# A change to a kernel

A Trainium2 kernel in Tile. Each change is traced through the code before it is run; then its result is given, and at the end why.

## The inputs

From the reference program:

~~~python
D_MODEL = 1024
BATCH = 1
SEQ = 256
DEPTH = 2
MLSTM_HEADS = 4
MLSTM_HEAD_DIM = D_MODEL // MLSTM_HEADS
MLSTM_WIDTH = MLSTM_HEADS * MLSTM_HEAD_DIM
MLSTM_CHUNK = 64
QK_CONV_WIDTH = 4
CONV_WIDTH = D_MODEL
SHORT_CONV_K = 3
D_FF = 3584
N_EXPERTS = 8
TOP_K = 2
N_DENSE = (DEPTH + 1) // 2
N_MOE = DEPTH // 2
ALPHA = (2 * DEPTH) ** 0.25
BETA = (8 * DEPTH) ** -0.25
LN_EPS = 1e-5
SPLIT_SIZES = (2 * MLSTM_WIDTH, MLSTM_WIDTH, MLSTM_WIDTH, MLSTM_HEADS, MLSTM_HEADS,
               CONV_WIDTH, CONV_WIDTH, CONV_WIDTH, D_MODEL, D_MODEL)
PROJ_WIDTH = sum(SPLIT_SIZES)
kernel_name = 'hybrid_mlstm_shortconv_moe_deepnorm'
_drawn_inputs = setup_inputs
def setup_inputs(seed: int = 0) -> dict:
    key = jax.random.key(seed)
    ks = jax.random.split(key, 20)
    f32 = jnp.float32
    nrm = lambda k, shape, scale: jax.random.normal(k, shape, f32) * scale
    D, H, W, Wc = D_MODEL, MLSTM_HEADS, MLSTM_WIDTH, CONV_WIDTH
    b_gates = jnp.concatenate(
        [nrm(ks[5], (DEPTH, H), 0.1),
         jnp.linspace(3.0, 6.0, H, dtype=f32)[None, :] + nrm(ks[6], (DEPTH, H), 0.1)], axis=-1)
    return {
        'x': nrm(ks[0], (BATCH, SEQ, D), 1.0),
        'c': nrm(ks[1], (BATCH, D), 1.0),
        'w_ada': nrm(ks[2], (DEPTH, D, 6 * D), 0.5 * D ** -0.5),
        'b_ada': nrm(ks[3], (DEPTH, 6 * D), 0.02),
        'w_in': nrm(ks[4], (DEPTH, D, PROJ_WIDTH), D ** -0.5),
        'b_gates': b_gates,
        'conv_qk': nrm(ks[7], (DEPTH, QK_CONV_WIDTH, 2 * W), QK_CONV_WIDTH ** -0.5),
        'hn_gain': 1.0 + nrm(ks[8], (DEPTH, W), 0.05),
        'conv_short': nrm(ks[9], (DEPTH, SHORT_CONV_K, Wc), SHORT_CONV_K ** -0.5),
        'w_out': nrm(ks[10], (DEPTH, D, D), BETA * D ** -0.5),
        'ln_g': 1.0 + nrm(ks[11], (DEPTH, 2, D), 0.05),
        'ln_b': nrm(ks[12], (DEPTH, 2, D), 0.02),
        'dense_w13': nrm(ks[13], (N_DENSE, D, 2 * D_FF), D ** -0.5),
        'dense_w2': nrm(ks[14], (N_DENSE, D_FF, D), BETA * D_FF ** -0.5),
        'w_router': nrm(ks[15], (N_MOE, D, N_EXPERTS), D ** -0.5),
        'moe_w13': nrm(ks[16], (N_MOE, N_EXPERTS, D, 2 * D_FF), D ** -0.5),
        'moe_w2': nrm(ks[17], (N_MOE, N_EXPERTS, D_FF, D), BETA * D_FF ** -0.5),
    }
def setup_inputs(seed=0):
    import zlib
    import numpy as np
    out = dict(_drawn_inputs(seed))
    spreads = {}
    factors = {'hn_gain': 3.098}
    for name, (base, spread) in spreads.items():
        noise = np.random.default_rng([zlib.crc32(name.encode()), seed]).standard_normal(out[name].shape)
        drawn = base * np.exp(spread * noise) if base else spread * noise
        out[name] = __import__('jax').numpy.asarray(drawn.astype(out[name].dtype))
    for name, factor in factors.items():
        out[name] = (out[name] * factor).astype(out[name].dtype)
    return out
~~~

## The kernel

This version passes the check below. Parts that the changes do not touch are left out, as marked.

~~~python
from collections import deque
from contextlib import ExitStack
import concourse.bass as bass
import concourse.tile as tile
from concourse import mybir
from concourse._compat import with_exitstack
from concourse.masks import make_identity
F32 = mybir.dt.float32
F32R = mybir.dt.float32r
BF = mybir.dt.bfloat16
I32 = mybir.dt.int32
AF = mybir.ActivationFunctionType
OP = mybir.AluOpType
AX = mybir.AxisListType
IN_ORDER = {mybir.EngineType.DVE, mybir.EngineType.Activation}
D = 1024
S = 256
H = 4
DH = 256
FF = 3584
NE = 8
KC = D // 128
STEPS = FF // 512
ALPHA = 4.0 ** 0.25
EPS = 1e-5
OFF = 1000.0
# ... lines 27 to 31 left out
LAST_STEPS = 2
NR = NE - 1
C_QK, C_V, C_O, C_IG, C_FG = 0, 2048, 3072, 4096, 4100
C_CB, C_CC, C_CX, C_GA, C_GB = 4104, 5128, 6152, 7176, 8200
SH_A, SC_A, G_A, SH_F, SC_F, G_F = range(6)
# ... lines 37 to 39 left out
def trunk(ctx: ExitStack, tc: tile.TileContext, x, c, w_ada, b_ada, w_in, w_gates, b_gates, conv_qk,
# ... lines 41 to 43 left out
    V, A, T, G = nc.vector, nc.scalar, nc.tensor, nc.gpsimd
    const = ctx.enter_context(tc.tile_pool(name="const", bufs=1))
    wts = ctx.enter_context(tc.tile_pool(name="wts", bufs=1))
    big = ctx.enter_context(tc.tile_pool(name="big", bufs=6))
    half = ctx.enter_context(tc.tile_pool(name="half", bufs=5))
    rows = ctx.enter_context(tc.tile_pool(name="rows", bufs=1))
    small = ctx.enter_context(tc.tile_pool(name="small", bufs=2))
    before_moe = ctx.enter_context(ExitStack())
    dense = before_moe.enter_context(tc.tile_pool(name="dense", bufs=1))
    psum = ctx.enter_context(tc.tile_pool(name="psum", bufs=8, space=bass.MemoryType.PSUM))
    def bank(shape=(128, 512), name="bank"):
        return psum.tile(list(shape), F32, tag="bank", name=name)
    def t8(name, dt=F32):
        return big.tile([128, KC, S], dt, tag="t8", name=name)
    def tok8(name, dt=F32):
        return big.tile([128, 2, D], dt, tag="t8", name=name)
    def h4(name, dt=F32, shape=(128, 4, S)):
        return half.tile(list(shape), dt, tag="h4", name=name)
    def bcast(src, n):
        return bass.AP(tensor=src.tensor, offset=src.offset, ap=[[0, 128], [1, n]])
    def split(hi, lo, src):
        A.copy(hi, src)
        V.tensor_tensor(lo, src, hi.bitcast(F32), op=OP.subtract)
# ... lines 67 to 73 left out
    ring("raw", [wts.tile([128, 2048], F32, name=f"raw{i}") for i in range(NRAW)])
# ... lines 75 to 83 left out
    def load(unit_):
        src, a = unit_[0:2]
        raw = turn("raw")
# ... lines 87 to 89 left out
    def convert(raw, later=False):
        a = raw.shape[1]
        hi = turn("hi").rearrange("p (a b) -> p a b", a=a)
        lo = turn("lo").rearrange("p (a b) -> p a b", a=a)
# ... lines 94 to 101 left out
    using = []
    def fits():
        live = [x[2] for x in loaded] + [x[3] for x in made if x[3]] + using
# ... lines 105 to 107 left out
        loaded.extend((h, unit_[2], loads[0]) for h in halves(load(unit_)))
# ... lines 109 to 115 left out
        V.tensor_tensor(lo, raw, hi.bitcast(F32), op=OP.subtract)
        return hi, lo, None, None
    def convert_ahead(n, least=0):
        while sum(x[0] is not None for x in made) < n or len(made) < least:
            load_ahead(1)
            if not loaded:
                break
            raw, kind, i = loaded.popleft()
            hl = (None, None) if kind == "plain" else convert(raw)
            made.append((*hl, None, None) if kind == "split" else (*hl, raw, i))
    def state():
        return [list(q) for q in (plan, loaded, made)], {k: t[0] for k, t in turns.items()}, loads[0]
    def restore(st):
        for q, old in zip((plan, loaded, made), st[0]):
            q.clear()
            q.extend(old)
        for k, n in st[1].items():
# ... lines 133 to 146 stand in the diff
        return [hl for _ in range(2) for hl in unit()]
    def cols(w, group, kind="split"):
        return [(w[:, group * 2 + kh, :], 4, kind) for kh in range(2)]
    def rows_of(w, u0, n=2, kind="split"):
        return [(w[:, u0 + u, :], 2, kind) for u in range(n)]
    def units_of(w):
        return w.rearrange("u p n -> p u n")
    def kview(w):
        return w.rearrange("(c p) n -> p c n", p=128)
    ident = const.tile([128, 128], F32, name="ident")
    make_identity(nc, ident)
    both = const.tile([128, 64], F32, name="both")
    V.tensor_tensor(both, ident[:, 0:64], ident[:, 64:128], op=OP.add)
    ones = const.tile([128, 128], F32, name="ones")
# ... lines 161 to 171 left out
        for d, src in srcs:
            nc.scalar.dma_start(r[d], src)
        pt = bank()
# ... lines 175 to 201 left out
    def ada_acc(l, s, hf, accs=None):
        c0 = s * D + hf * 512
        acc = accs or [dense.tile([128, 512], F32, tag=f"acc{i}", bufs=2 - i, name=f"acc{i}") for i in range(2)]
        for jh in range(2):
            raw = load((wada[l][:, (s * 2 + hf) * 2 + jh, :], 4))
# ... lines 207 to 216 left out
    def ada_col(l, s, dst, plus, hf, accs=None):
        acc = ada_acc(l, s, hf, accs)
# ... lines 219 to 227 left out
    def ada_row(l, s, dst, hf):
# ... lines 229 to 231 left out
        acc, = ada_acc(l, s, hf)
# ... lines 233 to 247 left out
        dst = small.tile([128, 8], F32, tag="adac", bufs=4, name="adac")
        tasks.extend([lambda hf=hf: ada_col(l, s, dst, plus, hf) for hf in range(2)])
        return dst
    def row_tasks(l, s):
        dst = (rows if s == G_F else dense).tile([128, D], F32, tag="g1", name="g1")
        tasks.extend([lambda hf=hf: ada_row(l, s, dst, hf) for hf in range(2)])
# ... lines 254 to 256 left out
        V.tensor_scalar(t, var, EPS, None, op0=OP.add)
        G.tensor_tensor(dst, t, neghalf, op=OP.pow)
# ... lines 259 to 267 left out
        def __init__(self, tb, y, xA, g1):
            self.tb, self.y, self.xA, self.g1 = tb, y, xA, g1
            self.r = h4("r", F32, (128, 2, 512))
            self.st = small.tile([128, 2, 6], F32, tag="st", name="st")
# ... lines 272 to 293 left out
        for tb in range(2):
# ... lines 295 to 301 left out
        V.tensor_tensor(Gc, g, sc1, op=OP.mult)
        V.tensor_tensor(Bc, b, sc1, op=OP.mult)
        V.tensor_tensor(Bc, Bc, sh, op=OP.add)
        return Gc, Bc
    def affine_tile(n, m):
        return small.tile([128, 512], F32, tag="hf", bufs=2, name="hf").rearrange("p (a b) -> p a b", a=n)[:, :, 0:m]
# ... lines 308 to 313 left out
        pt = bank((128, 4, 128))
        for cc in range(4):
# ... lines 316 to 320 left out
        for cc in range(4):
            ch = q * 4 + cc
            affine(t[:, cc], pt[:, cc], Gc[:, ch:ch + 1], Bc[:, ch:ch + 1], on_act)
        cs, s = slice(q * 4, q * 4 + 4), slice(tb * 128, tb * 128 + 128)
# ... lines 325 to 330 left out
        parts = list(unit())
# ... lines 332 to 358 left out
        for k2, (whi, wlo) in enumerate(unit()):
# ... lines 360 to 369 left out
        out_ = group_banks()
# ... lines 371 to 373 left out
    def passes(o, ahi, alo, whi, wlo, start, stop):
        T.matmul(o, ahi, whi, start=start, stop=False)
        T.matmul(o, alo, whi, start=False, stop=False)
        T.matmul(o, ahi, wlo, start=False, stop=stop)
    def proj_units(y, parts, k0, ahi, alo, start, stop):
        for tb in range(2):
# ... lines 380 to 395 left out
        for src, dst in ((slice(4, 8), slice(0, 4)), (slice(0, 4), slice(32, 36))):
# ... lines 397 to 409 left out
        A.activation(e, e, AF.Ln, bias=1.0)
        V.scalar_tensor_tensor(f, f, 0.0, e, op0=OP.min, op1=OP.subtract)
        V.tensor_tensor_scan(bb, ones[0:4, 0:1].to_broadcast([4, S]), f, 0.0, op0=OP.mult, op1=OP.add)
        V.tensor_tensor(r, r, bb, op=OP.subtract)
        V.tensor_tensor_scan(M, r, r, 0.0, op0=OP.max, op1=OP.max)
        V.tensor_tensor(e, bb, M, op=OP.add)
# ... lines 416 to 442 left out
        A.activation(W, W, AF.Exp, scale=-1.0)
        for d0 in (0, 256):
            G.affine_select(W[:, d0:d0 + 128], W[:, d0:d0 + 128], pattern=[[1, 128]], compare_op=OP.is_ge,
                            fill=0.0, base=0, channel_multiplier=-1)
        ps = bank()
# ... lines 448 to 456 left out
        for tb in range(2):
# ... lines 458 to 481 left out
        pt = bank((128, 2, S))
        for tb in range(2):
# ... lines 484 to 497 left out
        hi, lo = t8("h_hi", F32R), t8("h_lo", F32R)
# ... lines 499 to 541 left out
        lead[0] = AHEAD
# ... lines 543 to 615 left out
        lead[0] = 0
# ... lines 617 to 620 left out
        parts = two_units()
# ... lines 622 to 628 left out
    def ffn(norms, gb, Gc, Bc, l, g1):
        z = tok8("z")
        hi, lo = t8("h_hi", F32R), t8("h_lo", F32R)
        y = []
        def down(j, ghi, glo):
            if j == 0:
                y.extend([bank() for _ in range(2)] for _ in range(2))
            if j < STEPS - 1:
                for u in range(2):
                    for i, hl in enumerate(unit()):
                        proj_units(y, [hl], 2 * u + i, ghi, glo, j == 0 and u == 0 and i == 0, False)
            else:
                parts = two_units()
                convert_ahead(2)
                proj_units(y, parts, 0, ghi, glo, False, True)
        def up_tokens():
            s = h4("s", F32, (128, 2, 512))
            pas = {}
            def s_half(c0, tb, kh, parts):
# ... lines 648 to 650 left out
                for k in range(kh * 4, kh * 4 + 4):
                    whi, wlo = parts[k // 2]
# ... lines 653 to 661 left out
            ghi, glo = h4("g_hi", F32R), h4("g_lo", F32R)
# ... lines 663 to 673 left out
        for j in range(1, STEPS):
# ... lines 675 to 682 left out
            ghi, glo = h4("g_hi", F32R), h4("g_lo", F32R)
# ... lines 684 to 695 left out
    def moe(ctx, norms, gb, Gc, Bc, l, g1):
# ... lines 697 to 699 left out
        def h_out(tb, q, pt, on_act):
            for cc in range(4):
                ch = q * 4 + cc
# ... lines 703 to 712 left out
        for q in range(2):
            h_out(0, q, pts[q], True)
        ws = [next_half() for _ in range(2)]
        n1.out(z)
        before_moe.close()
        const = ctx.enter_context(tc.tile_pool(name="mconst", bufs=1))
        small = ctx.enter_context(tc.tile_pool(name="msmall", bufs=2))
        xgs = ctx.enter_context(tc.tile_pool(name="xgs", bufs=1))
        reorder("raw", [xgs.tile([128, 2048], F32, name=f"raw_moe{i}") for i in range(NRAW_MOE - NRAW - 1)]
# ... lines 722 to 734 stand in the diff
                        channel_multiplier=-1)
        ones_b = const.tile([128, 128], BF, name="ones_b")
        V.memset(ones_b, 1.0)
        lgT = small.tile([128, S], F32, tag="ss", bufs=4, name="lgT")[0:NE]
        def logits(tb):
            pl, ts = bank(), slice(tb * 128, tb * 128 + 128)
            for k in range(KC):
                T.matmul(pl[0:NE, 0:128], wr[:, k], hf[:, k, ts], start=k == 0, stop=k == KC - 1)
            return pl
        pls = [logits(0)]
        pts = [z_turned(1, z, q) for q in range(2)]
        made.append(low(*ws[0]))
        for q in range(2):
            h_out(1, q, pts[q], q == 0)
        A.copy(lgT[:, 0:128], pls[0][0:NE, 0:128])
# ... lines 750 to 752 left out
        pt = bank((128, 2, NE))
        for tb in range(2):
            T.transpose(pt[:, tb], lgT[:, tb * 128:tb * 128 + 128], ident[0:NE, 0:NE])
        def r8(name, n=NE, dt=F32):
            return const.tile([128, 2, n], dt, name=name)
# ... lines 758 to 769 left out
        V.tensor_tensor(mask, oh[0], oh[1], op=OP.add)
        pp = bank((128, 3, NE))
        for o, parts in ((2, ((ones_b, 0), (ones_b, 1))), (0, ((before, 0),)), (1, ((ones_b, 0), (before, 1)))):
            for i, (w, tb) in enumerate(parts):
                T.matmul(pp[:, o], w, mask[:, tb], start=i == 0, stop=i == len(parts) - 1)
        pos = r8("pos")
        V.scalar_tensor_tensor(pos, mask, -OFF, pp[:, 0:2], op0=OP.mult, op1=OP.add)
        gate = r8("gate")
        pos_r, gate_r = r8("pos_r", NR), r8("gate_r", NR)
        pos_x, gate_x = r8("pos_x", 1), r8("gate_x", 1)
        def col(t, e):
            return t[:, :, e:e + 1]
# ... lines 782 to 784 left out
        def order():
            key = const.tile([128, NR], F32, name="key")
            V.scalar_tensor_tensor(key, cnt[:, 0:NR], float(NE), iota8[:, 0, 0:NR], op0=OP.mult, op1=OP.subtract)
            above = const.tile([128, NR, NR], F32, name="above")
# ... lines 789 to 795 left out
            def ranked(src, dst):
                t = small.tile([128, NR, NR], F32, tag="rk", bufs=1, name="rk")
                V.tensor_tensor(t, sel_r, src[:, None, 0:NR].to_broadcast([128, NR, NR]), op=OP.mult)
                V.tensor_reduce(dst, t, axis=AX.X, op=OP.add)
# ... lines 800 to 802 left out
            cs = const.tile([128, NR], F32, name="cs")
# ... lines 804 to 815 left out
            for i, n in enumerate((5, 3)):
                V.tensor_scalar(few[:, i:i + 1], cs[:, NR - n:NR - n + 1], 64.0, None, op0=OP.is_gt)
            V.scalar_tensor_tensor(few[:, 0:1], few[:, 0:1], heavy, few[:, 1:2], op0=OP.mult, op1=OP.add)
            V.scalar_tensor_tensor(few[:, 0:1], light, 3.0, few[:, 0:1], op0=OP.mult, op1=OP.add)
            least = const.tile([128, 2], F32, name="least")
            V.tensor_scalar(least[:, 0:1], cs[:, 0:1], 160.0, None, op0=OP.is_le)
            V.tensor_scalar(least[:, 1:2], few[:, 0:1], 0.0, None, op0=OP.is_equal)
            V.tensor_tensor(least[:, 0:1], least[:, 0:1], least[:, 1:2], op=OP.mult)
            V.scalar_tensor_tensor(few[:, 0:1], few[:, 0:1], 1.0, least[:, 0:1], op0=OP.add, op1=OP.subtract)
            V.scalar_tensor_tensor(most, most, 6.0, few[:, 0:1], op0=OP.mult, op1=OP.add)
            V.tensor_copy(ints[:, NR:NE], most)
            for tb in range(2):
                ranked(pos[:, tb], pos_r[:, tb])
                ranked(gate[:, tb], gate_r[:, tb])
            for dst, src, o0, o6 in ((pos_x, pos_r, -128.0, -64.0), (gate_x, gate_r, 0.0, 0.0)):
                V.tensor_scalar(dst, col(src, 0), o0, heavy, op0=OP.add, op1=OP.mult)
# ... lines 832 to 851 stand in the diff
            Dm = small.tile([128, 2, len(blocks), 128], dt, tag="Dm", bufs=1, name="Dm")
            for tb in range(2):
                for i, pieces in enumerate(blocks):
                    w = 64 if narrow(pieces) else 128
# ... lines 856 to 863 stand in the diff
                for i2 in range(2):
                    ch = 2 * c2 + i2
                    pt = bank((128, 128))
                    for tb in range(2):
                        T.matmul(pt, z[:, tb, ch * 128:ch * 128 + 128], Dm[tb], start=tb == 0, stop=tb == 1)
                    affine(t[:, i2], pt, Gc[:, ch:ch + 1], Bc[:, ch:ch + 1], i2 == 0)
# ... lines 870 to 878 stand in the diff
                pt = bank((128, 2, n, 128))
                copy = A.copy if ch % 2 == 0 else V.tensor_copy
                for r in runs:
                    together = pair[r.start]
                    for o, h in enumerate((hhi, hlo)):
                        dst = pt[:, 0 if together else o, r].rearrange("p n s -> p (n s)")
                        for tb in range(2):
# ... lines 886 to 891 stand in the diff
                    for o in range(2):
                        copy(d[o][:, ch], pt[:, o, i])
# ... lines 894 to 901 stand in the diff
                    out_.append(Block(*d, pieces[0], left))
            return out_
        def back(block):
            pc, gc, slot = block
            pt = bank()
            for tb in range(2):
                t = small.tile([128, 128], F32, tag="Gt", bufs=1, name="Gt")
                V.tensor_scalar(t, slot, pc[:, tb], gc[:, tb], op0=OP.is_equal, op1=OP.mult)
                T.transpose(pt[:, tb * 128:tb * 128 + 128], t, ident)
            gs = small.tile([128, 1], F32, tag="gs", bufs=4, name="gs")
            V.tensor_reduce(gs, pt[:, 0:S], axis=AX.X, op=OP.add)
# ... lines 913 to 961 stand in the diff
            for b, s_ in zip(xs, s):
                n = s_.shape[1] // 128
                pt = bank((128, n, 128))
                for cc in range(n):
                    T.transpose(pt[:, cc], s_[:, cc * 128:cc * 128 + 128], ident)
                if b.lo is None:
                    ghi, glo = small.tile([128, 2, 128], F32, tag="mg", bufs=3, name="mg")[:, 0:n], None
                    A.copy(ghi, pt)
                else:
                    ghi, glo = (small.tile([128, n, 128], F32R, tag=f"mg{p}", bufs=2, name=f"mg_{p}")
                                for p in ("hi", "lo"))
                    split(ghi, glo, pt)
# ... lines 974 to 1027 stand in the diff
        def last_norm():
            raw = turn("raw")
            g, b = raw[:, 0:D], raw[:, D:2 * D]
            nc.sync.dma_start(g, bcast(ln_g[l, 1], D))
            nc.sync.dma_start(b, bcast(ln_b[l, 1], D))
            for tb in range(2):
                st = small.tile([128, 2, 6], F32, tag="fst", name="fst")
                r = acc[:, tb].rearrange("p (a b) -> p a b", a=2)
                for hf_ in range(2):
                    stats(st, r, hf_)
                mv, rstd = mean_rstd(st)
                for hf_ in range(2):
                    hs = slice(hf_ * 512, hf_ * 512 + 512)
                    o = acc[:, tb, hs]
                    V.scalar_tensor_tensor(o, o, mv[:, 0:1], g[:, hs], op0=OP.subtract, op1=OP.mult)
                    V.scalar_tensor_tensor(o, o, rstd, b[:, hs], op0=OP.mult, op1=OP.add)
                    nc.sync.dma_start(out[0].rearrange("(t p) d -> p t d", p=128)[:, tb, hs], o)
        def dyn(w, e):
            return w[bass.ds(e, 1)].rearrange("o u p n -> p (o u) n")
        last = NE - 1
        class Expert:
            def __init__(self, w, xs, kind="split"):
                self.w, self.xs, self.kind = w, xs, kind
                self.ys, self.bk, self.s, self.g = [], [], None, None
        def part(ex, j, what):
# ... lines 1053 to 1076 stand in the diff
            for i, (ex, j) in enumerate(steps):
                ups = ["up"] if ex.kind == "plain" else ["up a", "up b"]
                out_.append((ex, j, ups[0]))
                if i:
                    out_.append((*steps[i - 1], "down"))
                out_ += [(ex, j, p) for p in ups[1:]]
            return out_ + [(*steps[-1], "down")]
        def run(parts, at):
            behind_ = []
# ... lines 1086 to 1092 stand in the diff
                part(ex, j, what)
                background()
                turn_all()
# ... lines 1096 to 1107 stand in the diff
        V.tensor_tensor(e2, m[1], m[0], op=OP.subtract)
        A.activation(e2, e2, AF.Exp)
        V.tensor_scalar(p[1], e2, 1.0, None, op0=OP.add)
        V.reciprocal(p[0], p[1])
        V.tensor_tensor(p[1], e2, p[0], op=OP.mult)
        for i in range(2):
            V.tensor_tensor(oh[i], oh[i], p[i].to_broadcast([128, 2, NE]), op=OP.mult)
        V.tensor_tensor(gate, oh[0], oh[1], op=OP.add)
        gate0 = r8("gate0")
        V.tensor_copy(gate0, gate)
        order()
        hhi, hlo = tok8("h_hi", F32R), tok8("h_lo", F32R)
        for tb in range(2):
            for q in range(2):
                pt = bank((128, 4, 128))
                for cc in range(4):
                    T.transpose(pt[:, cc], hf[:, q * 4 + cc, tb * 128:tb * 128 + 128], ident)
                ds = slice(q * 512, q * 512 + 512)
                split(hhi[:, tb, ds], hlo[:, tb, ds], pt.rearrange("p a b -> p (a b)"))
        acc = residual(z, *gb)
        regs = [nc.values_load(ints[0:1, r:r + 1], engines=[mybir.EngineType.SP], min_val=0, max_val=last)
                for r in range(NR)]
        w_r = [(dyn(moe_w13, r), dyn(moe_w2, r)) for r in regs]
        def ranked_block(r):
# ... lines 1132 to 1153 stand in the diff
        load_ahead(2 * NRAW_MOE)
        early = state()
        def rest_of_last():
            restore(early)
            e = Expert(e_last.w, e_last.xs)
            e.ys = list(e_last.ys)
            return e, LAST_STEPS, STEPS
        def ranked(x_0, x_6, narrow):
# ... lines 1162 to 1171 stand in the diff
                order__.append(p)
                while (p[2] == "down" or not n) and i < len(heavy_) and done * (len(light_) - 4) <= end * n:
                    order__.append(heavy_[i])
                    done, i = done + cost[i], i + 1
            order__ += heavy_[i:]
            assert [p[1:] for p in order__[0:2]] == [p[1:] for p in first] and order__[0][0] is ex[-1]
            def fetch(blocks, rs, dsts):
                got = gather([[(*ranked_block(r)[0:2], slots[2 if r >= NR - narrow else 0]) for r in b]
# ... lines 1180 to 1186 stand in the diff
                                              [x_pairs[:, i] for i in range(len(rs) // 2)])
            lead[0] = NHI_MOE
            plan.extend(u for p in order__[len(first):] for u in part_units(*p))
            run(order__, at)
            assert not plan and not made and not loaded
            last_norm()
        def general():
            e7 = rest_of_last()
            for q in (plan, loaded, made):
                q.clear()
            parts = parts_of(e7)
            plan.extend(u for p in parts for u in part_units(*p))
            run(parts, {})
            lead[0] = 0
            ctr = const.tile([128, 1], F32, name="ctr")
            V.memset(ctr, 0.0)
            V.memset(gate0[:, :, last:NE], 0.0)
            with tc.For_i(0, NE, 1) as e:
                one = small.tile([128, 2, NE], F32, tag="one", name="one")
                V.tensor_scalar(one, iota8, ctr, None, op0=OP.is_equal)
                pg = small.tile([128, 3, 2, 1], F32, tag="pg", name="pg")
                for i, src in enumerate((pos, gate0, gate)):
                    t = small.tile([128, 2, NE], F32, tag="one2", name="one2")
                    V.tensor_tensor(t, one, src, op=OP.mult)
# ... lines 1211 to 1234 stand in the diff
            else:
                with tc.If(choice < n + 1) as cond_:
                    ways[n]()
                with cond_.Else():
                    choose(n + 1)
        choose(0)
    def layer_units(w13, w2, parts=0):
        w13, w2 = units_of(w13), units_of(w2)
        out_, n = [], parts or STEPS
        for j in range(n + 1):
            a, b = (cols(w13, j), cols(w13, STEPS + j)) if j < n else ([], [])
            d = rows_of(w2, j * 2 - 2) if j else []
            out_ += a + d + b if parts else a + b + d
        return out_
# ... lines 1249 to 1261 left out
        parts = []
        for s, dst, plus in ((SH_A, sh0, 0.0), (SC_A, sc0, 1.0)):
# ... lines 1264 to 1269 left out
        V.tensor_scalar(xA, z, ALPHA, None, op0=OP.mult)
        return xA
    norms = None
    for l in range(2):
# ... lines 1274 to 1279 left out
        g1 = row_tasks(l, G_A)
# ... lines 1281 to 1293 left out
def _laid_out(inputs):
# ... lines 1295 to 1302 left out
    def up(w):
        n = w.shape[0]
        return w.reshape(n, 2, 4, 128, 2 * STEPS, 512).transpose(0, 4, 1, 3, 2, 5).reshape(n, 4 * STEPS, 128, 2048)
    def down(w):
        n = w.shape[0]
        return w.reshape(n, 2 * STEPS, 2, 128, D).transpose(0, 1, 3, 2, 4).reshape(n, 2 * STEPS, 128, 2048)
# ... lines 1309 to 1312 left out
def kernel(**inputs):
# ... lines 1314 to 1321 left out
    for name in _INS:
        a = _np.ascontiguousarray(inputs[name])
        arrays[f"in_{name}_dram"] = a
        args.append(nc.dram_tensor(f"in_{name}_dram", a.shape, _mybir.dt.from_np(a.dtype), kind="ExternalInput").ap())
    for i, (shape, dtype) in enumerate(_OUTS):
        dt = _mybir.dt.from_np(_np.dtype(dtype))
        args.append(nc.dram_tensor(f"out_{i}_dram", shape, dt, kind="ExternalOutput").ap())
# ... lines 1329 to 1333 left out
~~~

## The check

Each version is built for the chip and then run in the instruction-level simulator with its race detector on. The run must end, and the outputs must be finite and agree with the reference within bounds. A version can fail by a data race, a semaphore race, a deadlock, NaN or inf, wrong values, a read of memory that it has not written, or a refusal by the build. The simulator fills memory that was never written with NaN and refuses most reads of bytes that still belong to an earlier tile. Tile gives a tile its slot at its first write; tiles of one tag take their slots in the order in which the code first writes them, while other ready work may be reordered; a deadlock over slots is found when the kernel is built. The race detector takes semaphore waits and drains, with what follows from them, as order. Queue order serves between TensorE's matmuls and transposes, except in the row-tile case below; on another engine it does not order a compute instruction's write after an earlier compute instruction's read, whatever the distance. It also counts as data races, when nothing orders them, two engines on one PSUM bank and 32-partition quadrant, reads included; two matmuls from different row tiles of one tiling mode into one bank and quadrant; and two Pool instructions in which different Q7 cores both read or both write the same 16 partitions, the cores being counted from each operand's start partition. A wait on an engine's compute instruction covers its earlier compute instructions. Most reads of SBUF or PSUM bytes last written under another tensor's name are refused, padding included.

## Change 1, to the kernel above

~~~diff
--- before.py
+++ after.py
@@ -133,14 +133,14 @@
             turns[k][0] = n
         loads[0] = st[2]
     lead = [0]
-    def unit(parts=2, hold=False):
+    def unit(parts=2):
         for _ in range(2):
             convert_ahead(0, 1)
             w = made.popleft()
             if w[3]:
                 using.append(w[3])
             yield w[0:parts]
-            if w[3] and not hold:
+            if w[3]:
                 using.remove(w[3])
             convert_ahead(lead[0])
     def two_units():
@@ -722,13 +722,12 @@
                 + [big.tile([128, 2048], F32, tag="t8", name="raw_big")] + turns["raw"][1])
         iota8 = const.tile([128, 2, NE], F32, name="iota8")
         G.iota(iota8, pattern=[[0, 2], [1, NE]], base=0, channel_multiplier=0, allow_small_or_imprecise_dtypes=True)
-        slots = [const.tile([128, 128], F32, name=f"slots{i}") for i in range(4)]
+        slots = [const.tile([128, 128], F32, name=f"slots{i}") for i in range(3)]
         for i in range(2):
             G.iota(slots[i], pattern=[[1, 128]], base=128 * i - int(OFF), channel_multiplier=0,
                    allow_small_or_imprecise_dtypes=True)
-        for i, n in ((2, 64), (3, 32)):
-            G.iota(slots[i].rearrange("p (a b) -> p a b", b=n), pattern=[[0, 128 // n], [1, n]], base=-int(OFF),
-                   channel_multiplier=0, allow_small_or_imprecise_dtypes=True)
+        G.iota(slots[2].rearrange("p (a b) -> p a b", b=64), pattern=[[0, 2], [1, 64]], base=-int(OFF),
+               channel_multiplier=0, allow_small_or_imprecise_dtypes=True)
         before = const.tile([128, 128], BF, name="before")
         V.memset(before, 1.0)
         G.affine_select(before, before, pattern=[[1, 128]], compare_op=OP.is_gt, fill=0.0, base=0,
@@ -832,20 +831,17 @@
                 t = small.tile([128, 2, 1], F32, tag="px", name="px")
                 V.tensor_scalar(t, col(src, NR - 1), o6, light, op0=OP.add, op1=OP.mult)
                 V.tensor_tensor(dst, dst, t, op=OP.add)
-        bits, sets = deque(), {}
-        def xset(odd):
-            odd %= 2
-            if odd not in sets:
-                t = (big.tile([128, 2, KC, 128], F32R, tag="t8", name="x_parts1") if odd else
-                     xgs.tile([128, 2, KC, 128], F32R, name="x_parts0"))
-                sets[odd] = t[:, 0], t[:, 1]
-            return sets[odd]
+        bits = deque()
+        x_parts = xgs.tile([128, 2, KC, 128], F32R, name="x_parts")
         class Block:
             def __init__(self, hi, lo, place, ready=None):
-                self.hi, self.lo, self.place, self.ready = hi, lo, place, ready
-                self.tiles, self.side = 128 // hi.shape[-1], lo is None
-            def fewer(self, n, slot):
-                return Block(self.hi[:, :, 0:n], None, (*self.place[0:2], slot), self.ready)
+                self.hi, self.lo, self.places, self.ready = hi, lo, [place], ready
+                self.side = lo is None
+        class Tall:
+            side = False
+            def __init__(self, x, places, ready):
+                self.x, self.places, self.ready, self.n = x, places, ready, x.shape[-1]
+                self.in_bank = 512 // self.n
         def narrow(pieces):
             return pieces[0][2] is slots[2]
         def places(blocks, dt):
@@ -856,8 +852,8 @@
                     for c, (pc, gc, slot) in enumerate(pieces):
                         V.tensor_scalar(Dm[:, tb, i, c * w:c * w + w], slot[:, 0:w], pc[:, tb], None, op0=OP.is_equal)
             return [Dm[:, tb].rearrange("p n s -> p (n s)") for tb in range(2)]
-        def gather_z(block, odd):
-            Dm, (hi, lo) = places([[block]], F32), xset(odd)
+        def gather_z(block):
+            Dm, hi, lo = places([[block]], F32), x_parts[:, 0], x_parts[:, 1]
             for c2 in range(KC // 2):
                 t = affine_tile(2, 128)
                 cs = slice(2 * c2, 2 * c2 + 2)
@@ -870,9 +866,9 @@
                 split(hi[:, cs], lo[:, cs], t)
             return Block(hi, lo, block)
         def gather(blocks, dsts, spread=True):
-            n, left = len(blocks), [KC]
+            n, left, whole = len(blocks), [KC], len(dsts) < len(blocks)
             Dm = places(blocks, F32R)
-            pair = [narrow(pieces) for pieces in blocks]
+            pair = [whole or narrow(pieces) for pieces in blocks]
             runs = [slice(0, n)] if len(set(pair)) == 1 else [slice(i, i + 1) for i in range(n)]
             def channel(ch):
                 left[0] -= 1
@@ -886,6 +882,9 @@
                             T.matmul(dst, h[:, tb, ch * 128:ch * 128 + 128], Dm[tb][:, r.start * 128:r.stop * 128],
                                      start=tb == 0 and not (together and o), stop=tb == 1 and not (together and not o))
                 for i, d in enumerate(dsts):
+                    if whole:
+                        copy(d[:, ch], pt[:, 0].rearrange("p n s -> p (n s)"))
+                        continue
                     if pair[i]:
                         copy(d[:, ch], pt[:, 0, i])
                         continue
@@ -894,8 +893,8 @@
             bits.extend([lambda ch=ch: channel(ch) for ch in range(KC)])
             if not spread:
                 bits_left(0)
-            out_ = []
-            for pieces, d in zip(blocks, dsts):
+            out_ = [left] if whole else []
+            for pieces, d in zip(blocks, () if whole else dsts):
                 if narrow(pieces):
                     out_ += [Block(d[:, :, c * 64:c * 64 + 64], None, pc, left) for c, pc in enumerate(pieces)]
                 else:
@@ -913,49 +912,50 @@
             DT = small.tile([128, S], F32, tag="DT", bufs=3, name="DT")
             V.tensor_scalar(DT, pt[:, 0:S], 0.0, None, op0=OP.is_gt)
             return gs, DT
-        def side_by_side(b, o, act, w, start, stop):
-            p, n = 128 // b.tiles, w.shape[1] // b.tiles
-            for c in range(b.tiles):
-                T.matmul(o[c * p:c * p + p, 0:n], act, w[:, c * n:c * n + n], start=start, stop=stop)
+        def side_by_side(o, act, w, start, stop):
+            n = w.shape[1] // 2
+            for c in range(2):
+                T.matmul(o[c * 64:c * 64 + 64, 0:n], act, w[:, c * n:c * n + n], start=start, stop=stop)
         def activations(b):
             if b.side:
-                return small.tile([128, 256], F32, tag="ss", bufs=4, name="ss")[:, 0:512 // b.tiles]
+                return small.tile([128, 256], F32, tag="ss", bufs=4, name="ss")
             return small.tile([128, 512], F32, tag="ms", bufs=2, name="ms")
-        def over_halves(xs, n, wide, side):
-            both_ = len({b.side for b in xs}) > 1
-            kept = []
-            for i, (whi, wlo, raw) in enumerate(w for _ in range(n) for w in unit(3, both_)):
-                kept.append(raw)
-                if not xs[0].side:
-                    wide(i, whi, wlo)
-                elif not both_:
-                    side(i, raw)
-            if both_:
-                for i, raw in enumerate(kept):
-                    side(i, raw)
-                using.clear()
-                convert_ahead(lead[0])
         def up(xs, s):
             first = s is None
             s = [activations(b) for b in xs] if first else s
             srcs = [bank() for _ in xs]
-            def wide(k2, whi, wlo):
+            for k2, w in enumerate(w for _ in range(2) for w in unit(3)):
+                whi, wlo, raw = w
                 for b, src in zip(xs, srcs):
-                    for kk in range(0 if b.side else 2):
+                    for kk in range(2):
                         k = k2 * 2 + kk
-                        passes(src, b.hi[:, k], b.lo[:, k], whi[:, kk], wlo[:, kk], k == 0, k == KC - 1)
-            def side(k2, raw):
-                for b, src in zip(xs, srcs):
-                    for kk in range(2 if b.side else 0):
-                        k = k2 * 2 + kk
-                        side_by_side(b, src, b.hi[:, k], raw[:, kk], k == 0, k == KC - 1)
-            over_halves(xs, 2, wide, side)
+                        if b.side:
+                            side_by_side(src, b.hi[:, k], raw[:, kk], k == 0, k == KC - 1)
+                        else:
+                            passes(src, b.hi[:, k], b.lo[:, k], whi[:, kk], wlo[:, kk], k == 0, k == KC - 1)
             for src, dst in zip(srcs, s):
                 src = src[:, 0:dst.shape[1]]
                 if first:
                     A.activation(dst, src, AF.Silu)
                 else:
                     V.tensor_tensor(dst, src, dst, op=OP.mult)
+            return s
+        def up_tall(x, s):
+            first, n = s is None, x.n
+            s = h4("s_tall", F32, (128, 4, n)) if first else s
+            srcs = [bank() for _ in range(2)]
+            for k2, w in enumerate(w for _ in range(2) for w in unit(3)):
+                for kk in range(2):
+                    k = k2 * 2 + kk
+                    for f in range(4):
+                        T.matmul(srcs[f // 2][:, f % 2 * n:f % 2 * n + n], w[2][:, kk, f * 128:f * 128 + 128], x.x[:, k],
+                                 start=k == 0 and f % 2 == 0, stop=k == KC - 1, skip_group_check=True)
+            for i, src in enumerate(srcs):
+                dst = s[:, 2 * i:2 * i + 2].rearrange("p a n -> p (a n)")
+                if first:
+                    A.activation(dst, src[:, 0:2 * n], AF.Silu)
+                else:
+                    V.tensor_tensor(dst, src[:, 0:2 * n], dst, op=OP.mult)
             return s
         def turned(xs, s):
             out_ = []
@@ -974,54 +974,71 @@
                 out_.append((ghi, glo))
             return out_
         def ybanks(xs):
+            if isinstance(xs[0], Tall):
+                return [ywide + [bank() for _ in range(-(-KC // xs[0].in_bank) - 2)]]
             return [bank() if b.side else ywide if b is xs[0] else [bank(), bank()] for b in xs]
+        def a_bit():
+            if bits:
+                bits.popleft()()
         def down(xs, j, ys, gs_):
-            def ends(cc):
-                return j == 0 and cc == 0, j == STEPS - 1 and cc == 3
-            def a_bit():
-                if bits:
-                    bits.popleft()()
-            def wide(cc, whi, wlo):
-                for b, y, (ghi, glo) in zip(xs, ys, gs_):
-                    for hf_ in range(0 if b.side else 2):
+            for cc, w in enumerate(w for _ in range(2) for w in unit(3)):
+                whi, wlo, raw = w
+                ends = j == 0 and cc == 0, j == STEPS - 1 and cc == 3
+                for b, y, (g, glo) in zip(xs, ys, gs_):
+                    if b.side:
+                        side_by_side(y, g[:, cc % 2, cc // 2 * 64:cc // 2 * 64 + 64], raw[:, 0], *ends)
+                        continue
+                    for hf_ in range(2):
                         hs = slice(hf_ * 512, hf_ * 512 + 512)
-                        passes(y[hf_], ghi[:, cc], glo[:, cc], whi[:, 0, hs], wlo[:, 0, hs], *ends(cc))
+                        passes(y[hf_], g[:, cc], glo[:, cc], whi[:, 0, hs], wlo[:, 0, hs], *ends)
                 a_bit()
-            def side(cc, raw):
-                for b, y, (g, _) in zip(xs, ys, gs_):
-                    if b.side:
-                        n, p = g.shape[1], 128 // b.tiles
-                        side_by_side(b, y, g[:, cc % n, cc // n * p:cc // n * p + p], raw[:, 0], *ends(cc))
-                if xs[0].side:
-                    a_bit()
-            over_halves(xs, 2, wide, side)
+        def down_tall(x, j, ys, g):
+            for cc, w in enumerate(w for _ in range(2) for w in unit(3)):
+                for d in range(KC):
+                    i = d % x.in_bank
+                    T.matmul(ys[d // x.in_bank][:, i * x.n:i * x.n + x.n], w[2][:, 0, d * 128:d * 128 + 128], g[:, cc],
+                             start=j == 0 and cc == 0 and i == 0, stop=j == STEPS - 1 and cc == 3,
+                             skip_group_check=True)
+                a_bit()
         def next_ys():
             ys_ring.rotate(1)
             return ys_ring[0]
+        def add(ys, DT, tb, ps, side=False):
+            pos_ = [bank() for _ in range(2)]
+            for hf_, po in enumerate(pos_):
+                p = slice(hf_ * 64, hf_ * 64 + 64) if side else ps
+                T.matmul(po, DT[p, tb * 128:tb * 128 + 128], ys[p, 0 if side else hf_], start=True, stop=True)
+            for hf_, po in enumerate(pos_):
+                a = acc[:, tb, hf_ * 512:hf_ * 512 + 512]
+                V.tensor_tensor(a, po, a, op=OP.add)
         def combine(b, y, gs, DT):
             ys = next_ys()
-            n = 1024 // b.tiles
-            if b.tiles == 4:
-                G.memset(ys, 0.0)
-            for c in range(2 if b.tiles < 4 else 4):
-                cs = slice(c * 512, c * 512 + 512) if b.tiles == 1 else slice(0, n)
-                ps = slice(c * 32, c * 32 + 32) if b.tiles == 4 else slice(0, 128)
-                src = y[c] if b.tiles == 1 else y[ps, cs]
-                dst = ys[ps, c * n // 512, c * n % 512:c * n % 512 + n] if b.tiles == 4 else ys[:, c]
-                if b.tiles == 2 and c:
-                    continue
-                g1_ = {1: g1, 2: g1_parts[:, 0], 4: g1_parts[:, 1]}[b.tiles][ps, cs]
-                V.scalar_tensor_tensor(dst, src, gs[ps], g1_, op0=OP.mult, op1=OP.mult)
-            def add(tb):
-                pos_ = [bank() for _ in range(2)]
-                for hf_, po in enumerate(pos_):
-                    ps = slice(hf_ * 64, hf_ * 64 + 64) if b.tiles == 2 else slice(0, 128)
-                    T.matmul(po, DT[ps, tb * 128:tb * 128 + 128], ys[ps, 0 if b.tiles == 2 else hf_], start=True,
-                             stop=True)
-                for hf_, po in enumerate(pos_):
-                    a = acc[:, tb, hf_ * 512:hf_ * 512 + 512]
-                    V.tensor_tensor(a, po, a, op=OP.add)
-            bits.extend([lambda tb=tb: add(tb) for tb in range(2)])
+            for c in range(1 if b.side else 2):
+                V.scalar_tensor_tensor(ys[:, c], y if b.side else y[c], gs,
+                                       g1_halves if b.side else g1[:, c * 512:c * 512 + 512], op0=OP.mult, op1=OP.mult)
+            bits.extend([lambda tb=tb: add(ys, DT, tb, slice(0, 128), b.side) for tb in range(2)])
+        def combine_tall(x, y, bk):
+            n = x.n
+            yt = [h4("y_tall", F32, (128, 4, n)) for _ in range(2)]
+            for i, o in enumerate(y):
+                d0, d1 = i * x.in_bank, min(KC, i * x.in_bank + x.in_bank)
+                while d0 < d1:
+                    e = min(d1, d0 // 4 * 4 + 4)
+                    o0 = d0 % x.in_bank * n
+                    A.copy(yt[d0 // 4][:, d0 % 4:d0 % 4 + e - d0].rearrange("p a n -> p (a n)"),
+                           o[:, o0:o0 + (e - d0) * n])
+                    d0 = e
+            def turn_half(ys, gs, s0, m, hf_):
+                pt = bank((128, 4, 128))
+                for cc in range(4):
+                    T.transpose(pt[0:m, cc], yt[hf_][:, cc, s0:s0 + m], ident)
+                V.scalar_tensor_tensor(ys[0:m, hf_], pt[0:m].rearrange("p a n -> p (a n)"), gs[0:m],
+                                       g1[0:m, hf_ * 512:hf_ * 512 + 512], op0=OP.mult, op1=OP.mult)
+            for i, (gs, DT) in enumerate(bk):
+                ys, s0 = next_ys(), i * 128
+                m = min(128, n - s0)
+                bits.extend([lambda ys=ys, gs=gs, s0=s0, m=m, hf_=hf_: turn_half(ys, gs, s0, m, hf_) for hf_ in range(2)])
+                bits.extend([lambda ys=ys, DT=DT, tb=tb, m=m: add(ys, DT, tb, slice(0, m)) for tb in range(2)])
         def bits_left(n):
             while len(bits) > n:
                 bits.popleft()()
@@ -1053,24 +1070,31 @@
             if what == "down":
                 if j == 0:
                     ex.ys = ybanks(ex.xs)
-                down(ex.xs, j, ex.ys, ex.g)
+                if ex.kind == "tall":
+                    down_tall(ex.xs[0], j, ex.ys[0], ex.g)
+                else:
+                    down(ex.xs, j, ex.ys, ex.g)
                 if j == STEPS - 1:
                     for b, y, bk in zip(ex.xs, ex.ys, ex.bk):
                         bits_left(2)
-                        combine(b, y, *bk)
+                        if ex.kind == "tall":
+                            combine_tall(b, y, bk)
+                        else:
+                            combine(b, y, *bk[0])
                 return
             for b in ex.xs:
                 while b.ready and b.ready[0]:
                     bits.popleft()()
+            up_, xs = (up_tall, ex.xs[0]) if ex.kind == "tall" else (up, ex.xs)
             if what in ("up", "up a"):
-                ex.s = up(ex.xs, None)
+                ex.s = up_(xs, None)
             if what in ("up", "up b"):
-                ex.s_done = up(ex.xs, ex.s)
+                ex.s_done = up_(xs, ex.s)
         def part_units(ex, j, what):
-            w13, w2 = ex.w
-            return ((cols(w13, j, ex.kind) if what in ("up", "up a") else [])
-                    + (cols(w13, STEPS + j, ex.kind) if what in ("up", "up b") else [])
-                    + (rows_of(w2, j * 2, 2, ex.kind) if what == "down" else []))
+            (w13, w2), kind = ex.w, "split" if ex.kind == "split" else "plain"
+            return ((cols(w13, j, kind) if what in ("up", "up a") else [])
+                    + (cols(w13, STEPS + j, kind) if what in ("up", "up b") else [])
+                    + (rows_of(w2, j * 2, 2, kind) if what == "down" else []))
         def parts_of(*runs):
             steps = [(ex, j) for ex, j0, j1 in runs for j in range(j0, j1)]
             out_ = []
@@ -1086,7 +1110,7 @@
             def turn_all():
                 while behind_:
                     e, _, s = behind_.pop(0)
-                    e.g = turned(e.xs, s)
+                    e.g = s if e.kind == "tall" else turned(e.xs, s)
             for ex, j, what in parts:
                 if what == "down" and any(e is ex and i == j for e, i, _ in behind_):
                     turn_all()
@@ -1096,12 +1120,12 @@
                 if what in ("up", "up b"):
                     behind_.append((ex, j, ex.s_done))
                     if j == STEPS - 3:
-                        ex.bk = [back(b.place) for b in ex.xs]
+                        ex.bk = [[back(p) for p in b.places] for b in ex.xs]
                     if (ex, j) in at:
                         at[ex, j]()
             turn_all()
             bits_left(0)
-        x_last = [gather_z((col(pos, last), col(gate, last), slots[0]), 0)]
+        x_last = [gather_z((col(pos, last), col(gate, last), slots[0]))]
         convert_ahead(NHI_MOE)
         lead[0] = NHI_MOE
         order_.close()
@@ -1132,22 +1156,25 @@
             return col(pos_r, r), col(gate_r, r), slots[0]
         def first_and_last():
             return gather([[ranked_block(0)], [(pos_x, gate_x, slots[2]), (*ranked_block(NR - 1)[0:2], slots[2])]],
-                          [xset(1), x_pair])
-        x_pair = h4("x_pair", F32, (128, KC, 128))
-        g1_parts = h4("g1_parts", F32, (128, 2, 512))
+                          [x_first])
+        def tall(n):
+            return [Tall(x_first[:, :, 0:n], [ranked_block(0), (pos_x, gate_x, slots[0])][0:-(-n // 128)], ready[0])]
+        def few_slots(i):
+            place = [(pos_x, gate_x, slots[2]), (*ranked_block(NR - 1)[0:2], slots[2])][i]
+            return Block(x_first[:, :, 128 + i * 64:192 + i * 64], None, place, ready[0])
+        x_first = big.tile([128, KC, 256], F32, tag="t8", name="x_first")
+        g1_halves = h4("g1_halves", F32, (128, 512))
         ys_ring = deque(h4("ys", F32, (128, 2, 512)) for _ in range(2))
         for t in ys_ring:
             G.memset(t[:, 0, 0:1], 0.0)
-        for i, p in ((0, 64), (1, 32)):
-            for c in range(128 // p):
-                ps, n = slice(c * p, c * p + p), 8 * p
-                A.copy(g1_parts[ps, i, 0:n], g1[ps, c * n:c * n + n])
+        for c in range(2):
+            A.copy(g1_halves[c * 64:c * 64 + 64], g1[c * 64:c * 64 + 64, c * 512:c * 512 + 512])
         x_pairs = big.tile([128, 2, KC, 128], F32, tag="t8", name="x_pairs")
         G.memset(x_pairs[:, 0, 0, 0:1], 0.0)
-        x_first = []
+        ready = []
         ywide = [bank() for _ in range(2)]
         e_last = Expert((units_of(moe_w13[last]), units_of(moe_w2[last])), x_last)
-        run(parts_of((e_last, 0, LAST_STEPS)), {(e_last, 0): lambda: x_first.extend(first_and_last())})
+        run(parts_of((e_last, 0, LAST_STEPS)), {(e_last, 0): lambda: ready.extend(first_and_last())})
         first = [(Expert(w_r[NR - 1], [], "plain"), 0, "up"), (e_last, LAST_STEPS, "up a")]
         plan.extend(u for p in first for u in part_units(*p))
         convert_ahead(NHI_MOE)
@@ -1162,10 +1189,10 @@
             e7 = rest_of_last()
             xs = [x_0] + [[] for _ in range(NR - 2)] + [x_6]
             ex = [Expert(w, x, "plain" if r >= NR - narrow else "split") for r, (w, x) in enumerate(zip(w_r, xs))]
-            ex[0].kind = "both" if len(x_0) > 1 else "split"
+            ex[0].kind = "tall"
             heavy_ = parts_of(e7, *((e, 0, STEPS) for e in ex[:NR - narrow]))
             light_ = parts_of(*((e, 0, STEPS) for e in ex[:NR - narrow - 1:-1]))
-            cost = [3 if len(e.xs) == 2 else 1 for e, _, _ in heavy_]
+            cost = [3 if e.kind == "tall" else 1 for e, _, _ in heavy_]
             end = sum(cost) if narrow > 1 else sum(c for c, p in zip(cost, heavy_) if p[0] in (e7[0], ex[0]))
             order__, done, i = [], 0, 0
             for n, p in enumerate(light_):
@@ -1180,7 +1207,8 @@
                               for b in blocks], dsts)
                 for r, x in zip(rs, got):
                     ex[r].xs.append(x)
-            at = {(ex[r], 2): lambda r=r: fetch([[r + 1]], [r + 1], [xset(r)]) for r in range(NR - narrow - 1)}
+            at = {(ex[r], STEPS - 1 if r else 2): lambda r=r: fetch([[r + 1]], [r + 1], [(x_parts[:, 0], x_parts[:, 1])])
+                  for r in range(NR - narrow - 1)}
             rs = list(range(NR - 2, NR - narrow - 1, -1))
             if rs:
                 at[ex[-1], 2] = lambda: fetch([rs[i:i + 2] for i in range(0, len(rs), 2)], rs,
@@ -1211,24 +1239,23 @@
                     V.tensor_reduce(pg[:, i], t, axis=AX.X, op=OP.add)
                 V.tensor_scalar(ctr, ctr, 1.0, None, op0=OP.add)
                 bls = [(pg[:, 0], pg[:, 1 + i], slots[i]) for i in range(2)]
-                xs = gather([[bl] for bl in bls], [xset(i) for i in range(2)], False)
-                ex = Expert((dyn(moe_w13, e), dyn(moe_w2, e)), xs)
+                xs = [Tall(x_first, bls, *gather([[bl] for bl in bls], [x_first], False))]
+                ex = Expert((dyn(moe_w13, e), dyn(moe_w2, e)), xs, "tall")
                 parts = [(ex, j, p) for j in range(STEPS) for p in ("up a", "up b", "down")]
                 plan.extend(u for p in parts for u in part_units(*p))
                 for _, j, p in parts:
                     if p == "down":
-                        ex.g = turned(xs, ex.s_done)
+                        ex.g = ex.s_done
                     if (j, p) == (STEPS - 1, "down"):
-                        ex.bk = [back(bl) for bl in bls]
+                        ex.bk = [[back(bl) for bl in bls]]
                     part(ex, j, p)
                 bits_left(0)
             last_norm()
-        x0, xx, x6 = x_first
         choice = nc.values_load(ints[0:1, NR:NE], min_val=0, max_val=9)
-        ways = [lambda: ranked([x0, xx.fewer(32, slots[3])], [x6], 5),
-                lambda: ranked([x0, xx], [x6], 5), lambda: ranked([x0, xx], [x6], 3),
-                lambda: ranked([x0, xx], [x6], 1), lambda: ranked([x0], [x6], 3),
-                lambda: ranked([x0], [xx, x6], 1), general]
+        x6 = few_slots(1)
+        ways = [lambda: ranked(tall(160), [x6], 5), lambda: ranked(tall(192), [x6], 5),
+                lambda: ranked(tall(192), [x6], 3), lambda: ranked(tall(192), [x6], 1),
+                lambda: ranked(tall(128), [x6], 3), lambda: ranked(tall(128), [few_slots(0), x6], 1), general]
         def choose(n):
             if n == len(ways) - 1:
                 ways[n]()
~~~

### Trace

1. The hunks in order.
- `unit`: `hold` goes; `using.remove` runs after every yield.
- `slots`: three tiles; the 32-wide one goes.
- `xset` becomes a single `x_parts` (xgs, F32R); new class `Tall`, `in_bank = 512 // n`.
- `gather_z` writes `x_parts`.
- `gather`: a `whole` mode, one copy of 256 columns per channel, returning `[left]`.
- `side_by_side` is fixed at two column tiles; `over_halves` goes; new `up_tall` (2 banks, `s_tall` in tag h4).
- `ybanks`, `down_tall`, `add`, `combine`, `combine_tall` (two `y_tall` in tag h4, deferred `turn_half`).
- `part`, `part_units`, `turn_all`, `ex.bk`: the tall kind, with weights loaded "plain".
- `x_first` is F32 in tag t8; `x_pair` goes; `g1_halves` replaces `g1_parts`.
- `ranked`: `ex[0]` is tall; the fetch moves to step 6 for r > 0.
- `general` and `ways` use `Tall`.

2. The `whole` gather. `first_and_last` passes 2 blocks and 1 destination, so `whole` is true, `pair = [True, True]` and there is one run `slice(0, 2)`. `dst = pt[:, 0, 0:2]` is 256 fp32 columns of one bank. `start` holds only at o=0, tb=0 and `stop` only at o=1, tb=1, so hi and lo form one group of four matmuls. `copy(d[:, ch], ...)` writes `x_first[:, ch]`, [128, 256], for ch 0 to 7. Columns 0-127 hold rank 0's slots 0-127, columns 128-191 the `pos_x` piece, columns 192-255 rank 6. `few_slots(0)` reads 128:192 and `few_slots(1)` reads 192:256, matching. `ready[0]` is `left`, filled at `(e_last, 0)` before any way is traced.

3. PSUM groups in `up_tall`. For n=192, f=0 writes `srcs[0][:, 0:192]` with start at k=0, f=1 writes 192:384 without start; f=2 and f=3 do the same in `srcs[1]`. The Trainium skill, "PSUM — Partial Sum Buffer", gives this idiom: the first flag clears the written-bits of the bank on the quadrants written, a later group in disjoint columns overwrites where bits are clear, and a second start would spoil the first group. Each bank gets one start, on all 128 partitions, and matmuls run in program order. For n=256 the columns end at 512. Operands `w[2]` (raw) and `x.x` are both F32. `g[:, cc]` then holds feature chunk cc by slot, the layout `down_tall` needs as moving operand.

4. Banks in `down_tall`. `in_bank` is 4, 3, 2, 2 for n = 128, 160, 192, 256, giving 2, 3, 4, 4 y banks (`ywide` plus 0, 1, 2, 2). For n=160, d=0,3,6 start banks 0,1,2 at j=0, cc=0; the other d overwrite once and then accumulate. Live count at the worst point: 4 y banks, 1 for a light side block, 2 `srcs`, total 7 of 8, with one left for `turned`, `back` or a channel. `add` needs 2 banks, but runs from `a_bit` in a down part, when `srcs` have been read. The old heavy part with wide and side blocks held 3 + 1; the new one holds one more, and still fits.

5. `combine_tall` for n=160. Bank 0: d 0-2 to `yt[0][:, 0:3]`. Bank 1: d0=3, e=4, o0=0 to `yt[0][:, 3:4]`; then d0=4, e=6, o0=160 to `yt[1][:, 0:2]`. Bank 2: d 6-7 to `yt[1][:, 2:4]`. All 8 chunks are written. `turn_half` transposes [128, m] into `pt[0:m, cc]` with m=128 and then 32; transposes overwrite. `ys[0:m]` is written, and `add` reads only `DT[0:m]` and `ys[0:m]`. The second place uses `slots[0]` with `pos_x`, whose offset `-128.0` makes rows 0..m-1 match the gathered 64-wide piece. The two `next_ys()` calls take both ring buffers while up to 2 older adds remain; those sit ahead in `bits`, so they are traced before `turn_half` writes.

6. One `x_parts` for consecutive split experts: is a write traced before the last read? The `at` hook fires after "up b". `ex[0]` reads `x_first`, and `e7` finished its ups before `ex[0]` starts, so the fetch at `(ex[0], 2)` overwrites dead data. For r > 0 the fetch fires after "up b" at j=6, the last read of `ex[r].xs`; `down` reads only g. Order in `parts_of`: up a(r,6), down(r,5), up b(r,6), up a(r+1,0). The fetch has appended `xs` by then and `while b.ready and b.ready[0]` drains the channels first. The hazards on one tile are Tile's to order.

7. Does the shared `left` counter survive several ways? It reaches 0 in the first `run`, so later ways pop nothing. In `general` `spread=False` drains at once. `x_first` is rewritten there with both 128-slot blocks, `whole` true again.

8. Tag h4, `bufs=5`. Persistent tiles before: `x_pair`, `g1_parts`, two `ys`, four. After: `g1_halves` and two `ys`, three, leaving two for `s_tall` and `y_tall`. Sizes fit: `s_tall` at most 4 x 256 x 4 = 4 KiB. `s_tall(j)` lives from "up a" j to down j. Order: up a(j+1), down(j), up b(j+1): two live at once, the third allocated after down(j) is traced. At down(0,6), `s_tall(5)` is released, `s_tall(6)` is released once `down_tall` ends; the copies into `yt[0]` and `yt[1]` follow it, so each finds a slot. `yt` is released by deferred `turn_half`, drained by later bits; no further `s_tall` follows in `ranked`. In `general`, `bits_left(0)` closes the body. The count is exactly 5, provided no earlier h4 tile, such as a norm's `r`, stays live; those lines (703-712, `residual`) are left out. The old code needed four slots only, so one such tile could have been tolerated there.

9. Tag t8, `bufs=6`. `x_parts1` leaves, `x_first` (8 x 256 x 4 = 8 KiB) enters: count unchanged. Its first write comes after the `x_pairs` memset in code order, as `x_parts1`'s did through `first_and_last`; a slot must be freed by `z` or `hf` after `residual`, both read before that point.

10. Raw ring. The tall kind takes "plain" units: `(None, None, raw, i)`, guarded by `using` for the length of each yield. No raw is held past its yield any more, so dropping `hold` removes no needed guard. The prefetched `first` units keep their kinds: `ex[-1]` stays plain and `e7` split. Unit counts per part are 2 units for each up and down, equal to `part_units`, so the closing assert on `plan` holds. `combine` for side blocks reads `g1_halves`, written on both 64-partition halves by `A.copy`; `add` with `side` sends the two row halves to separate banks.

11. Weighing. No fault follows from the printed lines. The riskiest new access is the shared-bank accumulation in `up_tall` and `down_tall`, closed by `start=k == 0 and f % 2 == 0` and `i == 0`. The next risk is a slot deadlock at build in tag h4 or PSUM, where the counts come to 5 of 5 and 7 of 8 and depend on unseen lifetimes. The forecast is a pass.

Verdict before the run: it passes the check (chance of passing: 66 in 100).

### Result

The version deadlocked.

~~~text
DeadlockException: Deadlock detected!
Tile s_tall_42116 (needed by I-42038, BassTileLoopBlock from kernel.py::1232) is waiting for a slot of tag 'h4' of pool 'half' (bufs=5); only 3 of that tag's slots are held (by g1_halves_8077, ys_8078, ys_8079), but this control-flow block can't start until as many are free as its body uses.
If the tiles on a line above must be live at the same time, raise bufs= for their tag or give some of them another tag.
  line 1356, in kernel: with _tile.TileContext(nc) as tc:
~~~

## Trying a fix

The message says that the `For_i` loop of `general` cannot start: `s_tall_42116` waits for tag `h4`, bufs=5, while g1_halves_8077, ys_8078 and ys_8079 hold 3. Two slots are free, so the body is counted as using more. Per iteration it names seven `s_tall` and two `y_tall` tiles; step 8 lets them take turns in two slots, which the build does not grant the loop as a block. Likely the body takes three: `g1_halves` is not read in it, but stays held outside for the `ranked` branches. The new `h4(...)` calls in `up_tall` and `combine_tall` set this off. A repair can take slot demand out of the block. Two persistent buffers claimed before `choose`, used in turn, need exactly 5 slots and no added memory; the `ranked` branches share the calls and are mended too.

~~~diff
--- before.py
+++ after.py
@@ -943,5 +943,5 @@
         def up_tall(x, s):
             first, n = s is None, x.n
-            s = h4("s_tall", F32, (128, 4, n)) if first else s
+            s = next_tall(n) if first else s
             srcs = [bank() for _ in range(2)]
             for k2, w in enumerate(w for _ in range(2) for w in unit(3)):
@@ -1018,7 +1018,10 @@
                                        g1_halves if b.side else g1[:, c * 512:c * 512 + 512], op0=OP.mult, op1=OP.mult)
             bits.extend([lambda tb=tb: add(ys, DT, tb, slice(0, 128), b.side) for tb in range(2)])
+        def next_tall(n):
+            tall_ring.rotate(1)
+            return tall_ring[0][:, 0:4 * n].rearrange("p (a n) -> p a n", a=4)
         def combine_tall(x, y, bk):
             n = x.n
-            yt = [h4("y_tall", F32, (128, 4, n)) for _ in range(2)]
+            yt = [next_tall(n) for _ in range(2)]
             for i, o in enumerate(y):
                 d0, d1 = i * x.in_bank, min(KC, i * x.in_bank + x.in_bank)
@@ -1168,4 +1171,7 @@
         for t in ys_ring:
             G.memset(t[:, 0, 0:1], 0.0)
+        tall_ring = deque(h4("tall", F32, (128, 1024)) for _ in range(2))
+        for t in tall_ring:
+            G.memset(t[:, 0:1], 0.0)
         for c in range(2):
             A.copy(g1_halves[c * 64:c * 64 + 64], g1[c * 64:c * 64 + 64, c * 512:c * 512 + 512])
~~~

No block asks for an `h4` slot any more: `g1_halves`, two `ys` and two `tall` tiles fill 5 of 5, and the message shows no other holder left. Rotation keeps s of steps j and j+1 apart; the y copies follow the last `down_tall`, and Tile orders the reuse. Each view is wholly written before it is read. The risks are an earlier norm tile still holding a slot at the memsets, or a bank or value fault that the deadlock hid; a pass is likelier. Chance of passing: 75 in 100.

The patched version passed the check.

The run confirms that taking both buffers out of the blocks cures the fault for the check; the patched version was not run on a chip. That the body takes three slots, because `g1_halves` is not read in it, stays untested. No message named a `ranked` branch, so "are mended too" claims a fault there that nothing showed. The patch gives up the release of the two slots between uses. The printed lines show no other place to mend.

## Why change 1 failed

The rule comes from the message and the patched version: a control-flow block starts only when as many slots of a tag are free as its body uses, tiles first written before the block not counted. At most two of the body's tall tiles need be live together in trace order, so the block's count exceeds that peak; how it counts is not shown. Before the change the printed loop body drew nothing from h4: `activations` and `turned` use `small`, and `ys_ring` is made outside.

On a chip. The build stops while the instructions are being ordered, so no program exists and nothing reaches a chip.

The trace in hindsight. Step 8 went wrong. It counted the persistent h4 tiles correctly as three, then closed the loop case with "In `general`, `bits_left(0)` closes the body." That assumed, unchecked, that slots need be free for a `tc.For_i` block only tile by tile, as in straight-line code. The printed `general` shows that its `part` calls reach both new `h4(...)` calls inside the loop. `ys_ring`, allocated and touched by a memset before the branches, showed how the passing kernel kept h4 tiles out of control-flow blocks.

Step 8 placed the remaining risk in an earlier tile such as `r`; the message lists no such holder, and the patched version, which holds all five slots from outside the branches, built and passed. Step 11 named an h4 deadlock as second risk but tied it to "unseen lifetimes". The runs showed no second fault.

To carry over. When a change puts a `tile()` call of a shared tag into a control-flow block, compare the slots that the body may use with those left free by tiles living across the block; peak liveness in trace order does not settle it. A body that first writes no more tiles of the tag than there are free slots, wherever they are allocated, cannot ask for too many. One that first writes more need not fail, but it is best built to know, or its tiles allocated and first written before the block, or, as the message says, some tiles given another tag or the tag more `bufs`.
